# A change to a kernel

A Trainium2 kernel in raw Bass. Each change is traced through the code before it is run; then its result is given, and at the end why.

## The inputs

From the reference program:

~~~python
D_MODEL = 1024
BATCH = 1
SEQ = 1024
DEPTH = 1
GRID_W = 64
HEAD_DIM = 64
RW_HEADS = 4
RW_WIDTH = RW_HEADS * HEAD_DIM
RW_DECAY_RANK = 32
RW_ICLR_RANK = 32
RW_GATE_RANK = 64
RW_GN_EPS = 64e-5
NA_HEADS = 4
NA_WIDTH = NA_HEADS * HEAD_DIM
NA_WIN_ROWS = 8
NA_WIN_COLS = 16
MLA_HEADS = 8
MLA_Q_RANK = 256
MLA_KV_RANK = 128
MLA_NOPE_DIM = 64
MLA_ROPE_DIM = 32
MLA_V_DIM = 64
MLA_WIDTH = MLA_HEADS * MLA_V_DIM
ROPE_THETA = 10000.0
Q_BLOCK = 128
MIX_WIDTH = RW_WIDTH + NA_WIDTH + MLA_WIDTH
RW_IN = 3 * RW_WIDTH + 2 * RW_DECAY_RANK + 2 * RW_ICLR_RANK + RW_GATE_RANK
NA_IN = 3 * NA_WIDTH
MLA_IN = MLA_Q_RANK + MLA_KV_RANK + MLA_ROPE_DIM
IN_WIDTH = RW_IN + NA_IN + MLA_IN
D_FF = -(-8 * D_MODEL // (3 * 256)) * 256
DN_ALPHA = (2 * DEPTH) ** 0.25
DN_BETA = (8 * DEPTH) ** -0.25
LN_EPS = 1e-5
RMS_EPS = 1e-6
NEG_INF = -1e30
kernel_name = "hybrid_rwkv7_natten2d_mla_encoder"
~~~

The reference program's inputs, by name, type and shape:

~~~text
x: float32 [1, 1024, 1024]
ln_in_g: float32 [1024]
ln_in_b: float32 [1024]
w_in: float32 [1, 1024, 2144]
rw_mu: float32 [1, 2, 960]
rw_w0: float32 [1, 2, 256]
rw_w2: float32 [1, 2, 32, 256]
rw_a0: float32 [1, 2, 256]
rw_a2: float32 [1, 2, 32, 256]
rw_g2: float32 [1, 64, 256]
rw_k_k: float32 [1, 256]
rw_k_a: float32 [1, 256]
rw_r_k: float32 [1, 4, 64]
rw_gn_g: float32 [1, 256]
rw_gn_b: float32 [1, 256]
na_rpb: float32 [1, 4, 15, 31]
mla_q_norm_g: float32 [1, 256]
mla_w_q_b: float32 [1, 256, 768]
mla_kv_norm_g: float32 [1, 128]
mla_w_kv_b: float32 [1, 128, 1024]
w_out: float32 [1, 1024, 1024]
ln1_g: float32 [1, 1024]
ln1_b: float32 [1, 1024]
w_ffn_gate: float32 [1, 1024, 2816]
w_ffn_up: float32 [1, 1024, 2816]
w_ffn_down: float32 [1, 2816, 1024]
ln2_g: float32 [1, 1024]
ln2_b: float32 [1, 1024]
~~~

## The kernel

This version passes the check below. Parts that the changes do not touch are left out, as marked.

~~~python
from contextlib import ExitStack
import concourse.bass as bass
from concourse import mybir
F32 = mybir.dt.float32
F32R = mybir.dt.float32r
ALU = mybir.AluOpType
ACT = mybir.ActivationFunctionType
AX = mybir.AxisListType
ds = bass.ds
P = 128
T = 1024
D = 1024
# ... lines 13 to 17 left out
FT = D_FF // P
# ... lines 19 to 26 left out
C_ID, C_HEADS, C_ONES, C_REC_F, C_REC_B, C_BEFORE_F, C_BEFORE_B, C_LV = 0, 1, 2, 3, 4, 5, 6, 7
# ... lines 28 to 41 left out
HF = FT // 2
# ... lines 43 to 96 left out
def bank_plan():
# ... lines 98 to 102 left out
        elif kind in TOGETHER:
            banks[job] = (4 + turn[0], 6 + turn[1])
            turn = [1 - turn[0], 1 - turn[1]]
        elif kind in LEVEL_JOBS:
            banks[job] = (4 + 2 * d + turn[d],)
            turn[d] = 1 - turn[d]
        elif kind in ("A", "KR", "R"):
# ... lines 110 to 115 left out
    last, before = {}, {}
    for job in PLAN:
        before[job] = sorted({last[b] for b in banks[job] if b in last})
        last.update(dict.fromkeys(banks[job], job))
    return banks, before
# ... lines 121 to 135 left out
def hybrid_encoder(nc, a, out):
    with ExitStack() as ctx:
# ... lines 138 to 160 left out
        def cst(c, n=1):
            return consts[:, c * P:(c + n) * P]
        def pcol(name, i=0, rows=slice(0, P)):
# ... lines 164 to 166 left out
        ident = cst(C_ID)
# ... lines 168 to 192 left out
        def window(row):
            first = min(max(row - 4, 0), 8)
            return first, first - row + 7
# ... lines 196 to 209 left out
        inv_own = [[reg(HT0 + 7168 + 256 * b, 256) for b in range(2)],
                   [reg(guard_at + 2 * T + 128 + 256 * b, 256) for b in range(2)]]
        g_max = stats[:, 136:152].rearrange("p (b c) -> p b c", b=2)
        HEADS = 8
# ... lines 214 to 270 left out
        def at_chunk(d, i):
            j = i if d == 0 else NT - 1 - i
            return slice(P * j, P * j + P)
        def keys(tile, d, hp, i, e):
            return tile[64 * e:64 * e + 64, 2 * d + hp, at_chunk(d, i)]
        def quads(d, p):
            even, odd = slice(64 * p, 64 * p + 32), slice(64 * p + 32, 64 * p + 64)
            return (even, odd) if d == 0 else (odd, even)
        def halves_of(d):
            low, high = slice(0, 64), slice(64, 128)
# ... lines 281 to 283 left out
        own_block = cst(C_BLOCK).rearrange("p (k c) -> p k c", c=32).unsqueeze(1).to_broadcast([P, 4, 4, 32])
# ... lines 285 to 357 left out
        psum = ctx.enter_context(nc.psum_tensor("psum", [P, 8, HALF], F32))
        def bank(b, cols=HALF, rows=slice(0, P)):
            return psum[rows, b, 0:cols]
# ... lines 361 to 397 left out
        s_done, e_ready, g_done, g_max_ready, pv_done, inverted, o_ready = (
            sem("s_done"), sem("e_ready"), sem("g_done"), sem("g_max_ready"), sem("pv_done"),
            sem("inverted"), sem("o_ready"))
# ... lines 401 to 444 left out
            eng.wait_ge(left_sums, 3 * f + 3)
        def gate_loaded(eng, f):
            eng.wait_ge(weights_in[f % 2], 16 * (NM // 2 + (f + 1) % 2) + 16 * (f // 2 + 1))
        def up_loaded(eng, f):
            eng.wait_ge(weights_in[2 + f % 2], 16 * HEADS + 16 * (f // 2 + 1))
        def act_kept(eng, step, n):
            f = first_of(step) + n
            if f < BACK:
                eng.wait_ge(rows_in_place[f // 4], 32 + 64)
            else:
                eng.wait_ge(ff_ready, count_at(2, f, 1))
        def right_summed(eng, step):
            phase, f = step
            eng.wait_ge(right_sums, {1: max(2, 3 * f + 1), 2: 3 * HF + f + 1, 3: min(3 * f + 5, 3 * HF)}[phase])
        def one_count(phase, f):
            return 16 * ((phase // 2) * ((HF + 1 - f % 2) // 2) + f // 2 + 1)
        out_sem = sem("out_written")
        block = ctx.enter_context(nc.Block())
        @block.sync
        def _(sp):
            for t in range(NT):
                sp.dma_start(resid[:, t, :], a["x"][t]).then_inc(rows_in_place[t // 2], 16)
                if t == 0:
                    sp.dma_start(ident, a["consts"][:, 0:P]).then_inc(ident_in, 16)
            sp.dma_start(w_raw[0], a["w_in"][0]).then_inc(weights_in[0], 16)
            sp.dma_start(consts[:, P:], a["consts"][:, P:]).then_inc(const_in, 16)
            sp.dma_start(w_raw[1], a["w_in"][1]).then_inc(weights_in[1], 16)
            sp.dma_start(wv_raw, a["w_nv"]).then_inc(wv_in, 16)
            with sp.Fori(0, NM // 2 - 1) as i:
                for s in range(NSLOT):
                    sp.wait_ge(p_lo_ready, i * 2 + (s + 1))
                    sp.dma_start(w_raw[s], a["w_in"][i * 2 + (s + 2)]).then_inc(weights_in[s], 16)
            sp.wait_ge(p_lo_ready, NM - 2)
            sp.dma_start(w_raw[0], a["w_in"][NM - 1]).then_inc(weights_in[0], 16)
            sp.wait_ge(wv_lo_ready, 4)
            sp.dma_start(lora_w, a["lora"][:, 0:8, :]).then_inc(lora_in, 16)
            sp.wait_ge(vproj_done, NT)
            for hp in range(2):
                sp.dma_start(na_bias[hp], a["rpb"][:, hp]).then_inc(bias_in, 16)
            sp.dma_start(rope_sb, a["rope"]).then_inc(rope_in, 16)
            for b in range(2):
                sp.dma_start(w_q[b], a["w_q"][b]).then_inc(weights_in[2 + b], 16)
                sp.dma_start(w_kv[b], a["w_kv"][b]).then_inc(weights_in[2 + b], 16)
            def head_max(i, b):
                sp.wait_ge(mt_copied, 2 * i + (b + 1))
                sp.dma_start(q_raw[b][96:97, :], max_row[0:NT, b, :]).then_inc(max_in[b], 16)
            def head_weights(i, b):
                sp.wait_ge(pr_v, 2 * i + (b + 1))
# ... lines 493 to 499 stand in the diff
                             inv_dram[b:b + 1, :].partition_broadcast(64)).then_inc(scale_in, 16)
            head_max(0, 0)
            head_weights(0, 0)
            sp.wait_ge(na_inv_ready, 2)
            for g in range(4):
                e, q = g // 2, 32 * (g % 2)
                sp.dma_start(na_dram[e].rearrange("(n q) -> n q", q=64)[:, q:q + 32],
                             na_turned[32 * g:32 * g + 32, :]).then_inc(scale_out, 16)
            sp.wait_ge(scale_out, 64)
            for e in range(2):
                sp.dma_start(na_scale[64 * e:64 * e + 64].rearrange("p h t -> p (h t)"),
                             na_dram[e:e + 1, :].partition_broadcast(64)).then_inc(scale_in, 16)
            head_max(0, 1)
            sp.wait_ge(scale_in, 32)
            spread_sums(0, 0)
            head_weights(0, 1)
            with sp.Fori(0, HEADS // 2 - 2) as j:
                head_max(j + 1, 0)
                spread_sums(j, 1)
                head_weights(j + 1, 0)
                head_max(j + 1, 1)
                spread_sums(j + 1, 0)
                head_weights(j + 1, 1)
            head_max(HEADS // 2 - 1, 0)
            spread_sums(HEADS // 2 - 2, 1)
            head_max(HEADS // 2 - 1, 1)
            spread_sums(HEADS // 2 - 1, 0, last=True)
            sp.dma_start(gate_w, a["lora"][:, 8:10, :]).then_inc(lora_in, 16)
            sp.wait_ge(o_ready, HEADS + 1)
            spread_sums(HEADS // 2 - 1, 1, last=True)
            sp.wait_ge(gate_done, 2)
            sp.dma_start(reg(W_OUT_AT[2], 1024), a["w_out"][2]).then_inc(w_out_in[0], 16)
            sp.wait_ge(job_done, max(DONE_AT[j] for j in PLAN if j[3] < NT // 2))
            for k in W_OUT_EARLY:
                sp.dma_start(w_out_half(k, 0), a["w_out"][k, :, 0:HALF]).then_inc(w_out_in[0], 16)
            sp.wait_ge(out_v, len(DVE_JOBS))
            sp.dma_start(reg(W_OUT_AT[7], 1024), a["w_out"][7]).then_inc(w_out_in[1], 16)
            for k in W_OUT_EARLY:
                sp.dma_start(w_out_half(k, 1), a["w_out"][k, :, HALF:1024]).then_inc(w_out_in[2], 16)
            for k in range(2):
                sp.dma_start(reg(W_OUT_AT[k], 1024), a["w_out"][k]).then_inc(w_out_in[3], 16)
            sp.dma_start(reg(X0, 8192), resid_dram).then_inc(resid_in, 16)
            for f in range(2):
                sp.dma_start(raw_gate[f], a["w_gate"][f]).then_inc(weights_in[f], 16)
                sp.dma_start(raw_up[f], a["w_up"][f]).then_inc(weights_in[2 + f], 16)
            sp.wait_ge(gn_ms, 2)
            for b in range(2):
                sp.dma_start(ln1_rows[b], a["rows"][2 + b:3 + b, :].partition_broadcast(P)).then_inc(rows1_in, 16)
# ... lines 548 to 630 left out
        def _(pool):
# ... lines 632 to 639 left out
            for t in range(NT):
                pool.wait_ge(ln_tr, 8 * (t // 4 + 1))
                own.add(pool.tensor_tensor(resid[:, t, :], resid[:, t, :], g_row, ALU.mult))
                own.wait()
                pool.tensor_tensor(resid[:, t, :], resid[:, t, :], b_row, ALU.add).then_inc(resid_ready, 1)
            pool.wait_ge(resid_ready, NT)
            pool.dma_start(resid_dram, reg(X0, 8192)).then_inc(spilled, 16)
            def ones(b):
                pool.memset(k_hi[b][96:97, :].bitcast(F32), 1.0).then_inc(k_ones, 1)
                pool.wait_ge(k_ones, b + 1)
            pool.wait_ge(vproj_done, NT)
            own.add(pool.memset(q_diag[:, :, :], 0.0))
            own.wait()
            ones(0)
            pool.wait_ge(rope_in, 16)
            pool.wait_ge(lat_ready, 3)
            pool.tensor_tensor(k_turned[64:96, :], gate_sh[64:96], rope_sb[64:96, :], ALU.mult).then_inc(kpe_ready, 1)
            pool.tensor_tensor(e_ring[0][64:96, :], gate_sh[96:128], rope_sb[96:128, :], ALU.mult).then_inc(kpe_ready, 1)
            pool.wait_ge(kpe_ready, 2)
            pool.tensor_tensor(k_turned[64:96, :], k_turned[64:96, :], e_ring[0][64:96, :], ALU.add).then_inc(kpe_ready, 1)
            own.wait()
            pool.wait_ge(evac_a, NM + NSLOT)
            pool.wait_ge(evac_v, NM + NSLOT)
            for n in range(NU):
                row, hp = n // 2, n % 2
                if n >= 2:
                    pool.wait_ge(na_s_done, n - 1)
                for e in range(2):
                    rows = slice(64 * e, 64 * e + 64)
                    pool.tensor_copy(q_diag[rows, n % 2, 64 * e:64 * e + 64],
                                     proj[rows, M_NQ + hp, 1 + 64 * row:1 + 64 * row + 64]).then_inc(q_diag_ready, 1)
            pool.wait_ge(q_diag_ready, 2 * NU)
            pool.wait_ge(na_pv, NU)
            ones(1)
            pool.wait_ge(z_sig, 8)
            pool.wait_ge(kk_ready, 2)
            pool.wait_ge(s_done, 1)
            for q in range(4):
                hp = q % 2
                own.add(pool.tensor_tensor(Bt[:, q], Kt[:, q], kk[:, hp], ALU.mult))
                own.wait()
                own.add(pool.tensor_scalar(Bt[:, q], Bt[:, q], -1.0, None, ALU.mult))
                own.add(pool.tensor_scalar(Kt[:, q], Kt[:, q], pcol("k_a", hp), one_less_ka[:, hp:hp + 1],
                                           ALU.mult, ALU.add))
                own.wait()
                own.add(pool.tensor_tensor(Kt[:, q], Kt[:, q], k_sh[:, hp], ALU.mult))
                own.wait()
                pool.wait_ge(ex_ready, 4 * (q + 1))
                own.add(pool.tensor_tensor(Bt[:, q], Bt[:, q], half, ALU.mult))
# ... lines 689 to 695 stand in the diff
                    computed(pool, ("G", d, m - 2, i))
                elif i:
                    computed(pool, ("G", d, m + 2, i - 1))
                pool.tensor_tensor(Lev[d][m % 2], Araw[i % 2][d], four_heads(cst((C_LV if d == 0 else C_LVT) + m - 1)),
                                   ALU.mult).then_inc(lev_ready, 1)
            def turned_full(d, m, i):
                if m == 1:
                    pool.wait_ge(inv0_ready, 2 * i + d + 1)
                    if i:
                        computed(pool, ("D6", 0, 0, i - 1))
                else:
                    pool.wait_ge(xt_ready, XTC_AT[d, m - 1, i])
                pool.tensor_tensor(Xt[d].rearrange("p h (k c) -> p h k c", c=32), spread(Xtcs[i % 2][d]), own_block,
                                   ALU.mult).then_inc(xt_full, 1)
            def own_blocks(full, compact, which, i):
                for d in range(2):
                    pool.wait_ge(xt_ready, XTC_AT[d, 4, i])
                    rows64 = halves_of(d)[which]
                    for at in (rows64.start, rows64.start + 32):
                        rows = slice(at, at + 32)
                        pool.tensor_copy(full[d][rows, :, rows], compact[d][rows]).then_inc(xt_full, 1)
            for i in range(NT):
                if i:
                    pool.wait_ge(xt_full, OTHER_HALF_AT[i - 1])
                for m in range(1, 5):
                    for d in range(2):
                        level(d, m, i)
                    for d in range(2):
                        turned_full(d, m, i)
                pool.wait_ge(xt_full, XT_AT[1, 4, i])
                own_blocks(X, Xcs[i % 2], 1, i)
                own_blocks(Xt, Xtcs[i % 2], 0, i)
                own_blocks(X, Xcs[i % 2], 0, i)
            pool.wait_ge(rows1_in, 32)
            for t in range(NT):
                pool.wait_ge(ln_tr, 2 * KT + 8 * (t // 4 + 1))
                if t >= 4:
                    pool.wait_ge(ff_done, FF_AT[t - 2, 1])
                own.add(pool.tensor_tensor(resid[:, t, :], resid[:, t, :], ln1_rows[0], ALU.mult))
                own.wait()
                pool.tensor_tensor(resid[:, t, :], resid[:, t, :], ln1_rows[1], ALU.add).then_inc(resid_ready, 1)
        @block.scalar
        def _(act):
            def sd_in(hf):
                act.wait_ge(var_ready, hf + 1)
                act.activation(sd[:, 4 * hf:4 * hf + 4], mv[:, 4 * hf:4 * hf + 4, 1], ACT.Sqrt).then_inc(sd_ready, 1)
            def p_hi(j):
                act.wait_ge(weights_in[j % 2], 16 * (j // 2) + 16)
                act.activation(w_parts[j % 2][0], w_raw[j % 2], ACT.Copy).then_inc(p_hi_ready, 1)
# ... lines 745 to 765 left out
            act.sem_inc(evac_a, NSLOT)
# ... lines 767 to 878 left out
            def head_exps(i, b, ahead, ahead2, with_decays=False, last=False):
                for kt in range(NT):
                    if with_decays and kt in (2, 6):
                        decays(2 * b + kt // 4)
                    act.wait_ge(s_done, 16 * i + (8 * b + kt + 1))
                    if kt >= NE:
                        act.wait_ge(pv_done, 8 * i + (4 * b + (kt - NE) // 2 + 1))
                    at = 2 * (1 - kt % 2)
                    act.activation(halves(e_ring[kt % NE]), psum[:, at:at + 2, :], ACT.Exp, scale=MLA_SCALE).then_inc(e_ready, 1)
# ... lines 888 to 893 left out
                row = HEADS // 2 - 1 if last else i
# ... lines 895 to 900 left out
            act.sem_inc(o_ready, 1)
# ... lines 902 to 906 left out
            with act.Fori(0, HEADS // 2 - 2) as j:
                for b in range(2):
                    head_exps(j + 1, b, True, True)
            for b in range(2):
                head_exps(HEADS // 2 - 1, b, b == 0, False, last=True)
# ... lines 912 to 1088 left out
            for f in range(2, FT):
                last = f == FT - 1
                copy_part(f, 0)
                if not last:
# ... lines 1093 to 1095 left out
                if last:
# ... lines 1097 to 1102 left out
                if last:
# ... lines 1104 to 1108 left out
                if not last:
# ... lines 1110 to 1119 left out
        def _(v):
            own = Chain(v, dve)
            def normalise_in(hf):
# ... lines 1123 to 1132 left out
                own.add(v.reciprocal(rs[:, 4 * hf:4 * hf + 4], sd[:, 4 * hf:4 * hf + 4]))
# ... lines 1134 to 1155 left out
            v.sem_inc(evac_v, NSLOT)
# ... lines 1157 to 1164 left out
            def inverse_norm(hp):
# ... lines 1166 to 1168 left out
                own.add(v.reciprocal(key_norm[hp], key_norm[hp]))
# ... lines 1170 to 1201 left out
            def unit_latents(j):
                v.wait_ge(ms_sd, j + 1)
                own.add(v.reciprocal(lat_sq[j], lat_sq[j]))
# ... lines 1205 to 1217 left out
            for n, (first, each) in enumerate(((0, 4), (4, 3))):
                v.tensor_copy(v_sh[n][0:64], v_na[64:128, first:first + each, :]).then_inc(shifted, 1)
                v.tensor_copy(v_sh[n][64:128], v_na[0:64, first + 1:first + 1 + each, :]).then_inc(shifted, 1)
            v.wait_ge(bias_in, 32)
            keep = cst(C_COLS)[:, 0:64].unsqueeze(1).to_broadcast([P, NDR, 64])
            fill = cst(C_COLS)[:, 64:128].unsqueeze(1).to_broadcast([P, NDR, 64])
# ... lines 1224 to 1241 left out
            def queries_lo(i, b, bank0=0):
                v.wait_ge(q_nope, 2 * i + (b + 1))
                v.tensor_tensor(halves(q_lo[b][0:64, :]), psum[0:64, bank0:bank0 + 2, :], halves(q_hi[b][0:64, :]),
                                ALU.subtract).then_inc(q_split, 1)
            def keys_lo(i, b, at=5):
                v.wait_ge(k_nope, 2 * i + (b + 1))
                for hf in range(NH):
                    cols = slice(HALF * hf, HALF * hf + HALF)
                    ins = v.tensor_tensor(k_lo[b][0:64, cols], psum[64 * hf:64 * hf + 64, at, :], k_hi[b][0:64, cols], ALU.subtract)
                ins.then_inc(k_split, 1)
            def turned_queries_lo(i, b):
                v.wait_ge(q_rounded, 2 * i + (b + 1))
                v.tensor_tensor(q_lo[b][64:96, :], q_raw[b][64:96, :], q_hi[b][64:96, :], ALU.subtract).then_inc(q_split, 1)
            def turned_keys_hi(b):
                v.wait_ge(kpe_ready, 2 * b + 3)
                v.tensor_copy(k_hi[b][64:96, :], k_turned[64:96, :]).then_inc(kpe_ready, 1)
            def turned_keys_lo(b):
                v.wait_ge(kpe_ready, 2 * b + 4)
                v.tensor_tensor(k_lo[b][64:96, :], k_turned[64:96, :], k_hi[b][64:96, :], ALU.subtract).then_inc(kpe_ready, 1)
            def row_max(i, b, t, bank0=4):
                v.wait_ge(g_done, 16 * i + (8 * b + t + 1))
                v.tensor_reduce(g_max[:, b, t:t + 1], psum[:, bank0:bank0 + 2, :], AX.XY, ALU.max,
                                negate=True).then_inc(g_max_ready, 1)
            for n in range(NU):
                row, hp, b = n // 2, n % 2, n % 2
                dr = window(row)[1]
                v.wait_ge(na_s_done, n + 1)
                if n >= 2:
                    v.wait_ge(na_e_ready, n - 1)
                v.scalar_tensor_tensor(out=na_s[:, b], in0=bank(b), scalar=0.125,
                                       in1=na_bias[hp][:, dr:dr + 8, :].rearrange("p r c -> p (r c)"),
                                       op0=ALU.mult, op1=ALU.add).then_inc(na_s_biased, 1)
                v.wait_ge(na_s_biased, n + 1)
                v.tensor_reduce(na_max[:, b:b + 1], na_s[:, b], AX.X, ALU.max,
                                negate=True).then_inc(na_max_ready, 1)
                if n == 0:
                    turned_keys_hi(0)
                elif n == 1:
                    turned_keys_lo(0)
                elif Q_UNIT < n <= Q_UNIT + 3:
                    turn_queries(0, 0, n - Q_UNIT - 1, 6)
                elif n == Q_UNIT + 4:
                    queries_lo(0, 0, 6)
                elif n == Q_UNIT + 5:
                    turned_queries_lo(0, 0)
                elif n == K_UNIT + 2:
                    keys_lo(0, 0, 6)
                elif n - 1 in G_UNITS:
                    row_max(0, 0, G_UNITS.index(n - 1), 6)
# ... lines 1291 to 1304 stand in the diff
                    own.add(v.tensor_tensor_scan(x[:, c], cst(C_ONES), x[:, c], 0.0, ALU.mult, ALU.add))
                own.wait()
                own.add(v.tensor_scalar(middle[:, q], x[:, :, P - 1], -0.5, None, ALU.mult))
                own.wait()
                v.tensor_tensor(x, x, middle[:, q].unsqueeze(2).to_broadcast([P, NT, P]), ALU.add).then_inc(sums_ready, 1)
            def head_steps(i, b, ahead, beside):
                nxt = (i + (b + 1) // 2, (b + 1) % 2)
                for kt in range(NT):
                    if ahead and kt:
                        row_max(*nxt, kt - 1)
                    if ahead and kt == NT - 1:
                        row_max(*nxt, kt)
                    beside(kt)
            def invert(i, b, last=False):
                v.wait_ge(pv_done, 8 * i + (4 * b + 4))
                v.reciprocal(inv_own[last][b], bank(7, 256)).then_inc(inverted, 1)
            def scale_pair(i, last=False):
                v.wait_ge(scale_in, 32 * i + 64)
                v.wait_ge(o_ready, 2 * i + 3)
                out = mix[:, ds(4 + i, 1), :].rearrange("p o c -> p (o c)")
                v.tensor_tensor(out, out, inv_row[last], ALU.mult)
            def scale_na(hp):
# ... lines 1327 to 1345 stand in the diff
            v.transpose(na_turned, na_sum).then_inc(na_inv_ready, 1)
            pair(0, None)
            with v.Fori(0, HEADS // 2 - 2) as j:
# ... lines 1349 to 1360 stand in the diff
            for q in range(4):
                hp = q % 2
                if q < 2:
                    v.tensor_tensor(by_chunk(At[:, q])[:, :, 0], by_chunk(kk[:, hp])[:, :, 0], lead[:, q],
                                    ALU.mult).then_inc(prods_ready, 1)
                    v.tensor_tensor(by_chunk(At[:, q])[:, :, 1:P], by_chunk(Rt[:, q])[:, :, 0:P - 1],
                                    by_chunk(kk[:, hp])[:, :, 1:P], ALU.mult).then_inc(prods_ready, 1)
                else:
                    v.tensor_tensor(At[:, q], Rt[:, q], kk[:, hp], ALU.mult).then_inc(prods_ready, 1)
                v.wait_ge(prods_ready, PRODS[q] - 1)
                v.tensor_tensor(Rt[:, q], Rt[:, q], r_sh[:, hp], ALU.mult).then_inc(prods_ready, 1)
                if q < 2:
                    v.wait_ge(prods_ready, PRODS[q])
                    v.scalar_tensor_tensor(out=bonus[:, hp], in0=Kt[:, q], scalar=pcol("r_k", hp), in1=Rt[:, q],
                                           op0=ALU.mult, op1=ALU.mult).then_inc(rk_ready, 1)
            for hp in range(2):
                v.wait_ge(bonus_done, hp + 1)
                v.tensor_tensor(halves(bonus[:, hp]), psum[:, 4 + 2 * hp:6 + 2 * hp, :], halves(v_sh2[:, hp]),
                                ALU.mult).then_inc(bonus_ready, 1)
            own.add(v.memset(sfac, 1.0))
            own.wait()
            own.add(v.tensor_tensor(sfac[:, 0:2, 0:NT - 1], gfac[:, 0:2, 0:NT - 1], gfac[:, 0:2, 1:NT], ALU.mult))
            for j in range(NT - 1):
                own.add(v.tensor_tensor(sfac[:, 2:4, j:j + 1], gfac[:, 2:4, NT - 1 - j:NT - j],
                                        gfac[:, 2:4, NT - 2 - j:NT - 1 - j], ALU.mult))
            own.wait()
            for ap in (y_out, *Zs, *X):
                v.memset(ap, 0.0).then_inc(y_cleared, 1)
            v.wait_ge(y_cleared, 5)
            for job in PLAN:
                kind, d, m, i = job
                if job in DVE_AT:
                    computed(v, job)
                b0 = BANKS[job][0]
                Xc, Xtc = Xcs[i % 2], Xtcs[i % 2]
                if kind == "A":
                    heads_of = two_banks(b0)
                    if i >= 2:
                        v.wait_ge(xt_full, OTHER_HALF_AT[i - 2])
                    v.wait_ge(out_a, ACT_AT[job])
                    for p in range(4):
                        rows = slice(32 * p, 32 * p + 32)
                        level0 = cst(C_OWN)[rows, 32 * d:32 * d + 32].unsqueeze(1).unsqueeze(1).to_broadcast([32, 2, 2, 32])
                        ins = v.tensor_tensor(Xtc[d][rows].rearrange("p (q e) c -> p e q c", e=2),
                                              heads_of[rows, :, 0:2, 32 * p:32 * p + 32], level0, ALU.mult)
                        if p < 3:
                            own.add(ins)
                    ins.then_inc(out_v, 1)
                    v.wait_ge(out_v, DVE_AT[job])
                    unit = cst(C_OWN)[:, 64:96].unsqueeze(1).to_broadcast([P, 4, 32])
# ... lines 1411 to 1433 left out
                elif kind == "KR":
                    heads_of = psum[:, b0:b0 + 2, :].rearrange("p e (q w t) -> p e q w t", q=2, w=2)
                    for w, dst, mask in ((0, KRm, (C_REC_F, C_REC_B)[d]), (1, KAm, (C_BEFORE_F, C_BEFORE_B)[d])):
                        ins = v.tensor_tensor(dst[d].rearrange("p (q e) t -> p e q t", e=2), heads_of[:, :, :, w, :],
                                              cst(mask).unsqueeze(1).unsqueeze(1).to_broadcast([P, 2, 2, P]), ALU.mult)
                    ins.then_inc(out_v, 1)
                elif kind == "R":
                    mask = (C_REC_F, C_REC_B)[d]
                    v.tensor_tensor(Rm[d].rearrange("p (q e) t -> p e q t", e=2), two_banks(b0)[:, :, 0:2, :],
                                    cst(mask).unsqueeze(1).unsqueeze(1).to_broadcast([P, 2, 2, P]),
                                    ALU.mult).then_inc(out_v, 1)
                    if d == 1 and i == 1:
                        scale_pair(HEADS // 2 - 1, last=True)
                elif kind == "S":
                    for e in range(2):
                        rows = slice(64 * e, 64 * e + 64)
# ... lines 1450 to 1466 left out
            for hp in range(2):
                v.wait_ge(gn_sd, hp + 1)
                own.add(v.reciprocal(Bt[:, hp], Bt[:, hp]))
# ... lines 1470 to 1483 left out
            def normalise1(hf):
                v.wait_ge(sd_ready, NH + hf + 1)
                own.add(v.reciprocal(rs[:, 4 * hf:4 * hf + 4], sd[:, 4 * hf:4 * hf + 4]))
# ... lines 1487 to 1496 left out
            def turned_lo(hf, n):
# ... lines 1498 to 1500 left out
                cols = slice(HALF * (k % 2), HALF * (k % 2) + HALF)
# ... lines 1502 to 1707 left out
            def add_product(phase, w, t):
# ... lines 1709 to 1713 left out
                if (phase, w) in ((0, 1), (2, 0), (2, 1)):
                    before = {(0, 1): x_read, (2, 0): y_read, (2, 1): x_read}[phase, w]
                    v.wait_ge(before, 4 * (phase // 2) + t + 1)
# ... lines 1717 to 1738 left out
            def scale2(t):
                v.wait_ge(sd_ready, 2 * NH + t + 1)
                own.add(v.reciprocal(rs[:, t:t + 1], sd[:, t:t + 1]))
# ... lines 1742 to 1745 left out
            for f in range(2, FT):
                last = f == FT - 1
                if not last:
# ... lines 1749 to 1753 left out
                if last:
# ... lines 1755 to 1759 left out
                if not last:
# ... lines 1761 to 1764 left out
                if last:
# ... lines 1766 to 1771 left out
                if not last:
# ... lines 1773 to 1821 left out
        def _(pe):
# ... lines 1823 to 1841 left out
            pe.sem_inc(proj_done, NSLOT)
# ... lines 1843 to 1848 left out
            def project(b, i, j):
# ... lines 1850 to 1853 left out
                for hf in range(NH):
                    cols = slice(hf * HALF, (hf + 1) * HALF)
# ... lines 1856 to 1885 left out
            for hp in range(2):
                pe.wait_ge(nrm_sq, hp + 1)
                over_channels(4 + 2 * hp, cst(C_HEADS), key_norm[hp]).then_inc(nrm_done, 1)
# ... lines 1889 to 1893 left out
            for j, tiles_of in enumerate(((0, 1), (2,))):
                pe.wait_ge(nrm_sd, j + 1)
                for hf in range(NH):
                    for n, m in enumerate(tiles_of):
                        mm = pe.matmul(bank(4 + 2 * j + hf), cst(C_ONES), lat_sq[m][:, hf * HALF:(hf + 1) * HALF],
# ... lines 1899 to 1914 left out
            def project_k(i, b, at=5):
                for hf in range(NH):
                    mm = pe.matmul(bank(at, rows=slice(64 * hf, 64 * hf + 64)), w_kv[b][:, 0:64],
                                   tok(M_CKV)[:, hf * HALF:(hf + 1) * HALF], start=True, stop=True, skip_group_check=True)
                mm.then_inc(pr_k, 1)
            def head_values(i, b, at=4):
                for t in range(NT):
                    for e in range(2):
                        first = t * P + 64 * e
                        mm = pe.matmul(psum[64 * e:64 * e + 64, at, 64 * t:64 * t + 64], tok(M_CKV)[:, first:first + 64],
# ... lines 1925 to 1943 left out
            for n in range(NU + 3):
                if n < NU:
                    row, hp, b = n // 2, n % 2, n % 2
                    first = window(row)[0]
# ... lines 1948 to 1950 left out
                    pe.matmul(bank(b), q_diag[:, b, :], proj[:, M_NK + hp, 1 + 64 * first:1 + 64 * first + HALF],
# ... lines 1952 to 1960 left out
                if n >= 3:
                    u = n - 3
                    row, hp, b = u // 2, u % 2, u % 2
                    first = window(row)[0]
                    pe.wait_ge(na_et_ready, u + 1)
                    if u >= 2:
                        pe.wait_ge(na_mixed, u - 1)
                    else:
                        pe.wait_ge(z_sig, 8)
                    for j in range(4):
                        at = first // 2 + j
                        vals = v_sh[at // 4][:, at % 4] if first % 2 else v_na[:, at]
                        for e in range(2):
                            mm = pe.matmul(psum[64 * e:64 * e + 64, 4 + b, 0:64], vals[:, hp * P + 64 * e:hp * P + 64 * e + 64],
                                           na_et[:, b, j * P + 64 * e:j * P + 64 * e + 64],
                                           start=(j == 0), stop=(j == 3), skip_group_check=True)
                    mm.then_inc(na_pv, 1)
                if n == Q_UNIT:
                    pe.wait_ge(lat_ready, 3)
                    project_q(0, 0, 6)
                elif n == K_UNIT:
                    pe.wait_ge(q_nope, 1)
                    pe.wait_ge(q_split, 1)
                    project_k(0, 0, 6)
                elif n == V_UNIT:
                    pe.wait_ge(k_nope, 1)
                    pe.wait_ge(k_split, 1)
                    head_values(0, 0, 6)
                elif n in G_UNITS:
                    pe.wait_ge(kpe_ready, 4)
                    guard(0, 0, G_UNITS.index(n), 6)
                elif n == G_UNITS[-1] + 2:
                    turn_max(0, 0, 6)
            pe.wait_ge(na_mixed, NU)
            def scores(i, b, kt, ahead):
                if kt == 0:
                    pe.wait_ge(max_ready, 2 * i + (b + 1))
                    pe.wait_ge(q_split, 4 * i + (2 * b + 2))
                    pe.wait_ge(k_split, 2 * i + (b + 1))
                if kt == 1:
                    pe.wait_ge(q_split, 4 * i + (2 * b + 2 + ahead))
                if kt >= 2:
                    pe.wait_ge(e_ready, 16 * i + (8 * b + kt - 1))
                keys_at = slice(kt * P, (kt + 1) * P)
                for n, (k_part, q_part, rows) in enumerate(((k_hi, q_hi, 97), (k_hi, q_lo, 96), (k_lo, q_hi, 96))):
                    for hf in range(NH):
                        mm = pe.matmul(bank(2 * (1 - kt % 2) + hf), k_part[b][0:rows, keys_at],
                                       q_part[b][0:rows, hf * HALF:(hf + 1) * HALF], start=(n == 0), stop=(n == 2))
                mm.then_inc(s_done, 1)
            def values(i, b, first):
# ... lines 2011 to 2017 stand in the diff
                            rows = slice(64 * hf + 32 * c, 64 * hf + 32 * c + 32)
# ... lines 2019 to 2024 stand in the diff
                                       e_ring[kt % NE][:, 256 * g:256 * g + 256],
                                       start=(kt == 0), stop=(kt == NT - 1), skip_group_check=True)
                mm.then_inc(pv_done, 1)
            def head(i, b, ahead, ahead2):
                nxt = (i + (b + 1) // 2, (b + 1) % 2)
                def ahead_guard(t):
                    if ahead:
                        guard(*nxt, t)
                scores(i, b, 0, ahead)
                scores(i, b, 1, ahead)
                ahead_guard(0)
                scores(i, b, 2, ahead)
                ahead_guard(1)
                scores(i, b, 3, ahead)
                ahead_guard(2)
                values(i, b, 0)
                ahead_guard(3)
                scores(i, b, 4, ahead)
                scores(i, b, 5, ahead)
                ahead_guard(4)
                values(i, b, 2)
                ahead_guard(5)
                scores(i, b, 6, ahead)
                ahead_guard(6)
                scores(i, b, 7, ahead)
                ahead_guard(7)
                values(i, b, 4)
                if ahead:
                    turn_max(*nxt)
                if ahead2:
                    pe.wait_ge(e_ready, 16 * i + (8 * b + 8))
                    project_q(i + 1, b)
                values(i, b, 6)
                if ahead2:
                    pe.wait_ge(mt_copied, 2 * nxt[0] + (nxt[1] + 1))
                    project_k(i + 1, b)
                    head_values(i + 1, b)
            project_q(0, 1)
            project_k(0, 1)
            head_values(0, 1)
            pe.wait_ge(mt_copied, 1)
            pe.wait_ge(kpe_ready, 7)
            pe.wait_ge(k_ones, 2)
            with pe.Fori(0, HEADS // 2 - 1) as i:
                for b in range(2):
                    head(i, b, True, True)
# ... lines 2071 to 2077 stand in the diff
            for hp in range(2):
                pe.wait_ge(rk_ready, hp + 1)
                pe.wait_ge(gate_ready, hp + 1)
                over_channels(4 + 2 * hp, cst(C_HEADS), bonus[:, hp]).then_inc(bonus_done, 1)
            for job in PLAN:
                kind, d, m, i = job
                banks = BANKS[job]
                for before in PREVIOUS[job]:
                    taken(pe, before)
                if job == PLAN[0]:
                    pe.wait_ge(bonus_ready, 2)
                b0 = banks[0]
                Xc, Xtc = Xcs[i % 2], Xtcs[i % 2]
                quarter = psum[:, b0, 0:P]
                if kind == "A":
                    for hp in range(2):
                        pe.wait_ge(kb_ready, 2 * d + hp + 1)
                        pe.wait_ge(prods_ready, PRODS[2 * d + hp])
                        for e in range(2):
                            mm = pe.matmul(psum[:, b0 + e, P * hp:P * hp + P], keys(At, d, hp, i, e), keys(Bt, d, hp, i, e),
                                           start=True, stop=True)
                elif kind == "KR":
                    for hp in range(2):
                        for e in range(2):
                            rows = slice(64 * e, 64 * e + 64)
                            both = prod[rows, ::3, 2 * d + hp, at_chunk(d, i)]
                            mm = pe.matmul(psum[:, b0 + e, 256 * hp:256 * hp + 256], keys(Kt, d, hp, i, e), both,
                                           start=True, stop=True)
                elif kind == "R":
                    for hp in range(2):
                        for e in range(2):
                            mm = pe.matmul(psum[:, b0 + e, P * hp:P * hp + P], keys(Bt, d, hp, i, e), keys(Rt, d, hp, i, e),
                                           start=True, stop=True)
                elif kind == "G":
                    if m == 1:
                        pe.wait_ge(inv0_ready, 2 * i + d + 1)
                    else:
                        taken(pe, ("E", d, m - 1, i))
                    pe.wait_ge(lev_ready, LEV_AT[d, m, i])
                    for h in range(4):
                        mm = pe.matmul(psum[32 * h:32 * h + 32, b0, 0:P], Xc[d][:, h, :], Lev[d][m % 2][:, h, :],
                                       start=True, stop=True, skip_group_check=True)
                elif kind in ("GT", "E"):
                    taken(pe, ("G" if kind == "GT" else "D", d, m, i))
                    mm = pe.transpose(quarter, (Gr if kind == "GT" else Dr)[d], ident)
                elif kind == "D":
                    taken(pe, ("GT", d, m, i))
                    pe.wait_ge(xt_full, XT_AT[d, m, i])
                    for h in range(4):
# ... lines 2127 to 2171 left out
                elif kind == "AX":
                    taken(pe, ("KR", d, 0, i))
                    taken(pe, ("V", d, 0, i))
                    for h in range(4):
                        for c in range(2):
                            rows = slice(64 * c, 64 * c + 64)
# ... lines 2178 to 2187 left out
                elif kind == "U":
# ... lines 2189 to 2191 left out
                    for h in range(4):
                        for c in range(2):
                            rows = slice(64 * c, 64 * c + 64)
# ... lines 2195 to 2197 left out
                elif kind == "Y":
# ... lines 2199 to 2203 left out
                    for hp in range(2):
                        cols = slice(P * hp, P * hp + P)
                        for last, (left, right) in enumerate(((Us, Rm), (tokv, KRm))):
                            for e in range(2):
                                rows = slice(64 * e, 64 * e + 64)
                                mm = pe.matmul(psum[rows, b0, cols], left[d][:, hp, rows], right[d][:, 2 * hp + e, :],
                                               start=False, stop=bool(last), skip_group_check=True)
                else:
                    taken(pe, ("U", d, 0, i))
                    taken(pe, ("tok", d, 0, i))
                    for hp in range(2):
                        cols = slice(P * hp, P * hp + P)
# ... lines 2216 to 2220 left out
            for hp in range(2):
                over_channels(2 * hp, cst(C_HEADS), y_out[:, hp]).then_inc(gn_mean, 1)
# ... lines 2223 to 2237 left out
            for hp in range(2):
                pe.wait_ge(gn_sq, hp + 1)
                over_channels(2 * hp, cst(C_HEADS), Bt[:, hp]).then_inc(gn_var, 1)
# ... lines 2241 to 2310 left out
            def down(p, t, first, last):
                phase, f, w = p
                hi, lo = left_parts(p)
                for n, (x, part) in enumerate(((hi, 0), (hi, 1), (lo, 0))):
                    mm = pe.matmul(bank(4 * w + t), x[:, t * P:(t + 1) * P], right_part(p, part), start=(first and n == 0),
                                   stop=(last and n == 2), skip_group_check=True)
                return mm
            for p in RING:
# ... lines 2319 to 2322 left out
                last = f == HF - 1
                for t in (range(3, -1, -1) if p == (0, 0, 1) else range(4)):
# ... lines 2325 to 2333 left out
                    mm = down(p, t, f == 0 and phase <= w, last)
                    if last:
                        mm.then_inc((x_done, y_done)[w], 1)
                if not last:
# ... lines 2338 to 2344 left out
def tables():
# ... lines 2346 to 2351 left out
    c[:, C_ONES] = 1
# ... lines 2353 to 2362 left out
    pair = (row // 2 == own // 2)
    c[:, C_OWN, 0:32] = pair & (row > own)
    c[:, C_OWN, 32:64] = pair & (row < own)
# ... lines 2366 to 2443 left out
~~~

## The check

Each version is built for the chip and then run in the instruction-level simulator with its race detector on. The run must end, and the outputs must be finite and agree with the reference within bounds. A version can fail by a data race, a semaphore race, a deadlock, NaN or inf, wrong values, a read of memory that it has not written, or a refusal by the build. The simulator fills memory that was never written with NaN and refuses most reads of bytes that still belong to an earlier tile. The race detector takes semaphore waits and drains, with what follows from them, as order. Queue order serves between TensorE's matmuls and transposes, except in the row-tile case below; on another engine it does not order a compute instruction's write after an earlier compute instruction's read, whatever the distance. It also counts as data races, when nothing orders them, two engines on one PSUM bank and 32-partition quadrant, reads included; two matmuls from different row tiles of one tiling mode into one bank and quadrant; and two Pool instructions in which different Q7 cores both read or both write the same 16 partitions, the cores being counted from each operand's start partition. A wait on an engine's compute instruction covers its earlier compute instructions. Most reads of SBUF or PSUM bytes last written under another tensor's name are refused, padding included.

## Change 1, to the kernel above

~~~diff
--- before.py
+++ after.py
@@ -493,7 +493,7 @@
                 sp.dma_start(w_q[b], a["w_q"][2 * i + (b + 2)]).then_inc(weights_in[2 + b], 16)
                 sp.dma_start(w_kv[b], a["w_kv"][2 * i + (b + 2)]).then_inc(weights_in[2 + b], 16)
             def spread_sums(i, b, last=False):
-                sp.wait_ge(inverted, 2 * i + (b + 2))
+                sp.wait_ge(inverted, 2 * i + (b + 3))
                 sp.dma_start(inv_dram[b].rearrange("(g c) -> g c", g=4), inv_own[last][b][0:P:32, :]).then_inc(scale_out, 16)
                 sp.wait_ge(scale_out, 32 * i + (64 + 16 * b + 16))
                 sp.dma_start(inv_row[last][64 * b:64 * b + 64, :],
@@ -689,7 +689,7 @@
                 own.wait()
                 pool.tensor_tensor(Kt[:, q], Kt[:, q], half, ALU.mult).then_inc(kb_ready, 1)
             pool.wait_ge(o_ready, HEADS + 1)
-            pool.wait_ge(inverted, HEADS + 1)
+            pool.wait_ge(inverted, HEADS + 2)
             def level(d, m, i):
                 pool.wait_ge(out_a, ACT_AT["A", d, 0, i])
                 if m >= 3:
@@ -1291,14 +1291,11 @@
             v.wait_ge(na_pv, NU)
             turned_keys_hi(1)
             turned_keys_lo(1)
-            def head_parts(i, b, before=False):
+            def head_parts(i, b):
                 for step in range(3):
                     turn_queries(i, b, step)
                 queries_lo(i, b)
                 keys_lo(i, b)
-                if before:
-                    invert(i - 1, b)
-                turned_queries_lo(i, b)
             def sums(q):
                 x = by_chunk(Rt[:, q])
                 for c in range(NT):
@@ -1327,19 +1324,28 @@
                 v.wait_ge(scale_in, 32)
                 v.wait_ge(na_mixed, NU + hp)
                 v.tensor_tensor(mix[:, 2 + hp], mix[:, 2 + hp], na_scale[:, hp], ALU.mult).then_inc(na_mixed, 1)
-            def pair(i, before):
+            def pair(i, before, last=False):
                 for b in range(2):
                     def beside(kt):
+                        if kt == 2 and (before is not None or b):
+                            invert(*((i, 0) if b else (before, 1)))
+                        elif kt == 3 and (before is not None or b) and not (last and b):
+                            turned_queries_lo(*((i + 1, 0) if b else (i, 1)))
                         if before is None and kt % 4 == 1:
                             sums(2 * b + kt // 4)
-                        if before is None and b and kt % 4 == 3:
-                            scale_na(kt // 4)
-                        if before is not None and b == 0 and kt == 5:
+                        if before is None and b and kt in (5, 7):
+                            scale_na((kt - 5) // 2)
+                        if before is not None and b == 0 and kt == 6:
                             scale_pair(before)
+                    if last and b:
+                        invert(i, 0, last=True)
+                        continue
                     head_steps(i, b, True, beside)
-                    head_parts(i + 1, b, True)
-            v.sem_inc(inverted, 1)
+                    if not last:
+                        head_parts(i + 1, b)
+            v.sem_inc(inverted, 2)
             head_parts(0, 1)
+            turned_queries_lo(0, 1)
             v.wait_ge(na_e_ready, NU)
             v.reciprocal(na_sum, na_sum).then_inc(na_inv_ready, 1)
             v.wait_ge(na_inv_ready, 1)
@@ -1349,12 +1355,7 @@
                 own.enter(j, 4)
                 pair(j + 1, j)
                 own.leave(HEADS // 2 - 2)
-            def beside_last(kt):
-                if kt == 5:
-                    scale_pair(HEADS // 2 - 2)
-            head_steps(HEADS // 2 - 1, 0, True, beside_last)
-            invert(HEADS // 2 - 1, 0, last=True)
-            head_steps(HEADS // 2 - 1, 1, False, lambda kt: None)
+            pair(HEADS // 2 - 1, HEADS // 2 - 2, last=True)
             invert(HEADS // 2 - 1, 1, last=True)
             v.wait_ge(kb_ready, 4)
             v.wait_ge(ex_ready, 16)
@@ -2011,7 +2012,6 @@
                 pe.wait_ge(e_ready, 16 * i + (8 * b + first + 2))
                 if first == 0:
                     pe.wait_ge(o_ready, 2 * i + (b + 1))
-                    pe.wait_ge(inverted, 2 * i + (b + 1))
                 for kt in (first, first + 1):
                     for c in range(2):
                         for hf in range(NH):
@@ -2019,6 +2019,8 @@
                             pe.matmul(bank(6, rows=rows), vh[b][:, kt, 32 * c:32 * c + 32],
                                       e_ring[kt % NE][:, hf * HALF:(hf + 1) * HALF],
                                       start=(kt == 0), stop=(kt == NT - 1), skip_group_check=True)
+                if first == 0:
+                    pe.wait_ge(inverted, 2 * i + (b + 2))
                 for kt in (first, first + 1):
                     for g in range(4):
                         mm = pe.matmul(bank(7, 256, slice(32 * g, 32 * g + 32)), cst(C_ONES)[:, 0:32],
@@ -2071,7 +2073,7 @@
             for b in range(2):
                 head(HEADS // 2 - 1, b, b == 0, False)
             pe.wait_ge(o_ready, HEADS + 1)
-            pe.wait_ge(inverted, HEADS + 1)
+            pe.wait_ge(inverted, HEADS + 2)
             pe.wait_ge(lora_in, 32)
             for hp in range(2):
                 over_channels(4 + 2 * hp, gate_w[:, hp, :], gate_sh).then_inc(gate_done, 1)
~~~

### Trace

1. Hunks in order.
 - `spread_sums` (SP): wait on `inverted` from 2i+b+2 to 2i+b+3.
 - Pool: final `inverted` wait from HEADS+1 to HEADS+2.
 - `head_parts` (Vector): loses `invert` and `turned_queries_lo`.
 - `pair`: `invert` at kt 2, `turned_queries_lo` at kt 3, `scale_na` at kt 5/7, `scale_pair` at kt 6; `last` form; initial `sem_inc(inverted, 2)`; one extra `turned_queries_lo(0, 1)`.
 - Tail: `pair(3, 2, last=True)` replaces the hand-written last heads.
 - `values` (PE): the `inverted` wait moves behind the bank 6 matmuls and becomes 2i+b+2.
 - PE: final `inverted` wait to HEADS+2.

2. Calls of `invert`. Write n = 2i+b, and HEADS//2 = 4. pair(0,None): b=0 none, b=1 gives (0,0). pair(1,0): (0,1), (1,0). pair(2,1): (1,1), (2,0). pair(3,2,last): (2,1) at kt 2, then `invert(i, 0, last=True)` gives (3,0). The following line gives (3,1). That is eight, each once, in head order. The semaphore starts at 2, so after invert n it holds n+3, ending at 10 = HEADS+2. The SP wait n+3 and both final waits match. No printed wait keeps the old base. Left-out Activation lines might name `inverted`; they cannot be judged.

3. Calls of `turned_queries_lo`. Head 0 in the NA loop, head 1 before `pair(0, None)`, head 2 in pair 0 b=1 through `(i + 1, 0)`, heads 3 and 4 in pair 1, heads 5 and 6 in pair 2, head 7 in pair 3 b=0. The last b=1 branch ends at `continue`. Is `q_split` still a sequence lo, turned, lo, turned? After head 1 it is 4. `head_parts(1,0)` gives 5, head 2's turned part at kt 3 gives 6, `head_parts(1,1)` gives 7, and so on; head 7's `queries_lo` gives 15 and its turned part 16. The same parts own the same counts as before.

4. Does a PE wait on `q_split` now close a cycle? `scores` of head n, kt 0, needs 2n+2, the turned part of n. It is issued during head n-1's steps at kt 3, after `row_max(n, 2)`, which needs guard 2 of head n. PE issues that guard inside head n-1, before `values(first=0)`. No cycle. kt 1 needs 2n+3, `queries_lo(n+1)`, issued after head n-1's steps. For the last head `ahead` is False, so 16 is enough. `guard` itself is left out; if it waited for the turned low half of its own head, guard 0 would wait on an instruction behind `row_max` 0. The separate `q_split` waits in `scores` suggest that it needs only the high parts, but the printed lines do not settle it.

5. Bank 7. Old head n-1 sums are read by `v.reciprocal(inv_own[last][b], bank(7, 256))`. PE's first write for head n follows `pe.wait_ge(inverted, 2 * i + (b + 2))`, value n+2, which is invert n-1 exactly. n=0: 2, met by the seed. n=1: 3, invert(0,0). n=7: 9, invert(3,0). The PSUM page forbids two engines on one bank and quadrant; PE is meanwhile on bank 6 and other banks, and the bank 7 matmuls stand behind the wait. Bank 6 needs only `o_ready` n+1, which still precedes its matmuls; no printed Vector line in this phase reads bank 6 in a head.

6. Can that wait stall for ever? Head n on PE: scores 0 to 3 with guards 0, 1, 2, then `values`. Vector reaches `invert` at kt 2 after `row_max` of guards 0 and 1 only, both already issued. `invert(n-1)` waits `pv_done` 4n, from `values(n-1, 6)`, earlier on PE. For n=1 `sums(2)` stands in front at kt 1; its printed body has own waits only. For n=7 nothing but `head_steps(3, 0)` precedes, and its guards belong to head 6. It moves on.

7. The turned part's inputs. `q_rounded` n+2 for head n+1 was formerly awaited straight after head n-1's steps; it is now awaited later, so it is reachable. Overwrite of `q_raw[b]` by `turn_queries(n+2)` after `turned_queries_lo(n)` read it: Vector queue order does not serve for a write after a read. Closing chain: `q_split` 2n+2 is awaited by PE `scores(n, 0)`, later guards increment `g_done`, and Vector's `row_max` of head n's steps awaits it before `head_parts(n+2)`. The write of `q_lo[b][64:96]` for n+1 comes later than before, after the same last reader, head n-1.

8. `inv_own[0][b]` reuse. `invert(i+1, 0)` is in pair i+1, b=1, kt 2. The DMA that read the (i,0) values was followed by the row DMA on `scale_in`, and `scale_pair(i)` at b=0, kt 6 awaits 32i+64, both halves. `invert(i+1, 1)` comes later still. Closed. The last buffers are written in the same places as before, so their overlap with the guard area gains nothing.

9. `inv_row` and the ambiguity of `scale_in`. Could spread (i+1,0) help to meet the count 32i+64 while (i,1) is partial, which the DMA page warns of for shared semaphores? It waits for `inverted` 2i+5, invert(i+1,0), behind `scale_pair(i)`. A wait on an engine's compute instruction covers its earlier compute instructions, so the overwrite of `inv_row` is also ordered. The last case: (3,0) waits for 9, behind `scale_pair(2)` at 128. `scale_na` awaits 32; SP itself awaited 32 before any spread, so only the two NA DMAs can meet it.

10. SP's order. `spread_sums(0,0)` now blocks until head 1, kt 2. The max of head 1 was issued before it by `head_max(0, 1)`. The weights of head 3, behind it, are needed only at head 1's end. Loop: `head_max(j+1,0)` precedes `spread_sums(j,1)`, which is released at kt 2 of head 2j+2; the weights behind it serve that head's end, and `head_max(j+1,1)` serves the next head. Tail: `head_max(3,1)` precedes `spread_sums(3,0)`. Vector's `scale_pair(j)` at kt 6 follows the invert at kt 2 that releases its spread. No cycle.

11. `own.enter(j, 4)`: neither moved function uses `own`, and each looped pair still runs two `head_parts`, so the per-trip count holds. `invert` and the tensor operands are unchanged, so no new legality question arises.

12. Weighing: every printed count agrees and each moved access has its order. The riskiest is the bank 7 rewrite, closed by the wait for n+2 in `values`. The remaining risk is hidden code: waits in `guard`, or `inverted` in left-out lines, which would show as a deadlock or a race. The forecast is a pass.

Verdict before the run: it passes the check (chance of passing: 86 in 100).

### Result

The version passed the check.

## Why change 1 passed

A near version failed with a data race:

~~~text
PsumBankConflict: PSUM bank conflict (core 0): PE WRITE(psum) and the earlier DVE READ(psum) both use PSUM bank 7, partitions 0-31, and nothing orders them: the earlier instruction is DVE instruction #281 and engine PE is only synchronized with DVE instructions through #280.
Prior Instruction I-4526 : DVE Reciprocal wait:S[pv_done]>=4 out=[dt.float32@arena_set+38944:[[50080, 128], [1, 256]]] in=[dt.float32@psum_set+3584:[[4096, 128], [1, 256]]]  update:S[inverted]++1
[cut]
~~~

From that version to this one:

~~~diff
--- before.py
+++ after.py
@@ -1315,5 +1315,5 @@
             def invert(i, b, last=False):
                 v.wait_ge(pv_done, 8 * i + (4 * b + 4))
-                v.reciprocal(inv_own[last][b], psum[:, 7, 256 * b:256 * b + 256]).then_inc(inverted, 1)
+                v.reciprocal(inv_own[last][b], bank(7, 256)).then_inc(inverted, 1)
             def scale_pair(i, last=False):
                 v.wait_ge(scale_in, 32 * i + 64)
@@ -2013,5 +2013,4 @@
                 if first == 0:
                     pe.wait_ge(o_ready, 2 * i + (b + 1))
-                    pe.wait_ge(inverted, 2 * i + (b + 1))
                 for kt in (first, first + 1):
                     for c in range(2):
@@ -2021,7 +2020,9 @@
                                       e_ring[kt % NE][:, hf * HALF:(hf + 1) * HALF],
                                       start=(kt == 0), stop=(kt == NT - 1), skip_group_check=True)
+                if first == 0:
+                    pe.wait_ge(inverted, 2 * i + (b + 2))
                 for kt in (first, first + 1):
                     for g in range(4):
-                        mm = pe.matmul(psum[32 * g:32 * g + 32, 7, 256 * b:256 * b + 256], cst(C_ONES)[:, 0:32],
+                        mm = pe.matmul(bank(7, 256, slice(32 * g, 32 * g + 32)), cst(C_ONES)[:, 0:32],
                                        e_ring[kt % NE][:, 256 * g:256 * g + 256],
                                        start=(kt == 0), stop=(kt == NT - 1), skip_group_check=True)
~~~

The place most likely to break is PSUM bank 7, which every head uses for its sums. Vector reads it in `v.reciprocal(inv_own[last][b], bank(7, 256))`, and for heads 0 to 5 this change moves that read to kt 2 of the next head's steps. PE may then already be at that head's values. With n = 2i+b, the seed of 2 makes `invert` of head n leave `inverted` at n+3. `pe.wait_ge(inverted, 2 * i + (b + 2))` asks for n+2, which is the read of head n-1, and it stands directly before the bank 7 matmuls.

The near version split bank 7 by columns, `256 * b`, and waited for only `2 * i + (b + 1)`. Head 1 then asked for 2, which the seed already met. The message names the Reciprocal with `S[pv_done]>=4`, reading at 3584 (7 × 512), so it is `invert(0, 0)`. PE is ordered only through DVE #280, and the read is #281. The PE write is not named; likely it is head 1's first sums matmul. Disjoint columns do not help: the PSUM page and the check both count bank and 32-partition quadrant. The bank 6 matmuls can stand before the wait because `invert` does not read bank 6.

On a chip. No chip run of this version is shown, and a pass in the simulator leaves that open.

The trace in hindsight. The forecast was right. Step 5 decided it: it recounted the wait as n+2 and matched it to the read of head n-1. The near run supports this, since a wait one lower left that read unordered. One detail is false. Step 6 says of `head_steps(3, 0)` that "its guards belong to head 6"; they belong to head 7, since `nxt` is (3, 1). PE issues them during head 6, so the conclusion stands. The pass settles the doubts of steps 2 and 4 about left-out lines, as far as the simulator goes: neither the unseen part of `guard` nor unseen uses of `inverted` cause a deadlock or race there. Step 7 also rested on the left-out `turn_queries`.

To carry over. When a PSUM read moves behind the next round's work and a semaphore's seed changes, recount which read the writer's wait covers, and do so by bank and quadrant, because splitting the columns gives no protection.
